# A change to a kernel

A Trainium2 kernel in raw Bass. Each change is traced through the code before it is run; then its result is given, and at the end why.

## The inputs

From the reference program:

~~~python
D_MODEL = 1024
BATCH = 1
SEQ = 256
DEPTH = 2
GRID_W = 64
CTX_LEN = 256
EPS = 1e-6
N_MOD = 6
HEAD_DIM = 64
N_Q_HEADS = 8
N_KV_HEADS = 2
Q_PER_KV = N_Q_HEADS // N_KV_HEADS
WINDOW = 128
ATTN_BLOCK = 128
BAND = 3 * ATTN_BLOCK
ROPE_BASE = 10000.0
FNET_GROUPS = 4
FNET_GROUP_DIM = 128
FNET_WIDTH = FNET_GROUPS * FNET_GROUP_DIM
HYENA_WIDTH = 512
HYENA_ORDER = 2
SHORT_CONV = 3
FILTER_EMB = 33
FILTER_BANDS = (FILTER_EMB - 1) // 2
FILTER_HIDDEN = 64
DECAY_TARGET = 1e-2
FAST_DECAY_PCT = 0.3
SLOW_DECAY_PCT = 1.5
ATTN_WIDTH = N_Q_HEADS * HEAD_DIM
KV_WIDTH = N_KV_HEADS * HEAD_DIM
N_BRANCHES = 3
Q_OFF = 0
K_OFF = Q_OFF + ATTN_WIDTH
V_OFF = K_OFF + KV_WIDTH
F_OFF = V_OFF + KV_WIDTH
H_OFF = F_OFF + FNET_WIDTH
G_OFF = H_OFF + (HYENA_ORDER + 1) * HYENA_WIDTH
IN_WIDTH = G_OFF + N_BRANCHES * D_MODEL
N_EXPERTS = 16
N_GROUPS = 4
EXPERTS_PER_GROUP = N_EXPERTS // N_GROUPS
TOP_K = 2
EXPERT_FF = 1024
EXPERT_BLOCK = 128
~~~

The reference program's inputs, by name, type and shape:

~~~text
x: float32 [1, 256, 1024]
c: float32 [1, 1024]
ctx: float32 [1, 256, 1024]
c_ctx: float32 [1024]
w_mod: float32 [2, 1024, 6144]
b_mod: float32 [2, 6144]
norm_mix: float32 [2, 1024]
norm_ffn: float32 [2, 1024]
w_in: float32 [2, 1024, 5888]
attn_sink: float32 [2, 8]
conv_w: float32 [2, 3, 1536]
conv_b: float32 [2, 1536]
filt_w1: float32 [2, 33, 64]
filt_b1: float32 [2, 64]
filt_freq: float32 [2, 64]
filt_w2: float32 [2, 64, 64]
filt_b2: float32 [2, 64]
filt_w3: float32 [2, 64, 2048]
hyena_bias: float32 [2, 2, 512]
w_branch_attn: float32 [2, 512, 1024]
w_branch_fnet: float32 [2, 512, 1024]
w_branch_hyena: float32 [2, 512, 1024]
w_out: float32 [2, 1024, 1024]
w_router: float32 [1024, 16]
b_router: float32 [16]
w_exp_gate: float32 [2, 16, 1024, 1024]
w_exp_up: float32 [2, 16, 1024, 1024]
w_exp_down: float32 [2, 16, 1024, 1024]
norm_final: float32 [1024]
~~~

## The kernel

This version passes the check below. Parts that the changes do not touch are left out, as marked.

~~~python
from contextlib import ExitStack
import concourse.bass as bass
from concourse import mybir
F32 = mybir.dt.float32
F32R = mybir.dt.float32r
I32 = mybir.dt.int32
ALU = mybir.AluOpType
ACT = mybir.ActivationFunctionType
AX = mybir.AxisListType
P = 128
D = 1024
KB = D // P
SEQ = 256
DEPTH = 2
HD = 64
# ... lines 16 to 20 left out
CH = 512
SLOT = KB * CH
# ... lines 23 to 25 left out
MOD_BANK = 7
EARLY_BANK = 5
UNIT = 4 * CH
PER_EXPERT = 12
# ... lines 30 to 35 stand in the diff
INV_2PI = 0.15915494309189535
PI = 3.1415925
C_ID, C_TRI, C_ONE = 0, 128, 256
C_DFT = 384
C_INV = C_DFT + 2 * 6 * P
C_ROPE = C_INV + 4 * SEQ
C_MASK = C_ROPE + 2 * 4 * HD
C_EXP = C_MASK + 2 * 512
C_END = C_EXP + 64
# ... lines 45 to 118 left out
    for br in range(3):
# ... lines 120 to 126 left out
        for half in range(2):
# ... lines 128 to 150 left out
    return "act" if name[0] == "fr" else "dve"
FILTER_STEPS = 8
GROUPS = [(l, part) for l in range(DEPTH) for part in range(3)]
# ... lines 154 to 162 stand in the diff
def hybrid_kernel(nc, A, out):
    jobs = [(("fc",), "dve")]
    for kind, *what in OPENING:
        if kind == "filter":
# ... lines 167 to 188 left out
        for br, (g, wb) in enumerate((("ga", "w_branch_attn"), ("gf", "w_branch_fnet"), ("gh", "w_branch_hyena"))):
# ... lines 190 to 210 left out
    with ctx:
        def sb(name, shape, dt=F32):
            return ctx.enter_context(nc.sbuf_tensor(name, shape, dt))
        def sem(name):
            return ctx.enter_context(nc.semaphore(name))
        bank = [ctx.enter_context(nc.psum_tensor(f"bank{i}", [P, 512], F32)) for i in range(8)]
# ... lines 217 to 223 left out
        work = sb("work", [P, 8192])
        mixed_at = -(-nc.sbuf_base // 32) * 32
        mixed = sb("mixed", [P, 7168])
        const = sb("const", [P, C_END])
        ident = const[:, C_ID:C_ID + P]
        tri = const[:, C_TRI:C_TRI + P]
# ... lines 230 to 235 stand in the diff
        M = 3 * SLOT
        def lent(a, n):
            return ring[:, M + a:M + a + n]
        z = lent(0, 6144).rearrange("p (t c n) -> p t c n", t=4, c=3)
# ... lines 240 to 254 left out
        pq = lent(11264, 1024).rearrange("p (i n) -> p i n", i=2)
# ... lines 256 to 262 left out
        rnorm = [[filt_abs[0][0][0][:, 1, :], mixed[:, 2560:3072]], [filt_abs[1][o][0][:, 1, :] for o in range(2)]]
        rcol = [mixed[:, at:at + 8].rearrange("p (o j) -> p o j", o=2) for at in (3300, 5120)]
        zero_i = mixed[:, 2240:2240 + ROWS_PER_PART].bitcast(I32)
        zeros = mixed[0:4, 5632:5632 + 3 * HY]
# ... lines 267 to 275 stand in the diff
        Yspec = work[:, 0:4096].rearrange("p (s b n) -> p s b n", s=2, b=4)
        hy_tmp = work[:, 4096:5120].rearrange("p (i n) -> p i n", i=2)
        rope_tmp = work[:, 4096:5120].rearrange("p (i n) -> p i n", i=2)
        krow = work[:, 5120:5632].rearrange("p (t n) -> p t n", t=4)
        conv_w = [mixed[:, at:at + 2048].rearrange("p (j n) -> p j n", j=4) for at in (5120, 3072)]
# ... lines 281 to 288 left out
        frow = mixed[:, 3072:5120].rearrange("p (t n) -> p t n", t=4)
        yfT = mixed[:, 5120:7168].rearrange("p (j n) -> p j n", j=4)
        branch_T = [yaT, yfT, yhT]
        xs = mixed[:, 0:2048].rearrange("p (i n) -> p i n", i=2)
        place = [mixed[:, at:at + 512].rearrange("p (t n) -> p t n", t=4) for at in (0, 3072)]
        slot_no = mixed[:, 512:640]
        silu = mixed[:, 4096:5120].rearrange("p (i n) -> p i n", i=2)
        hexp = mixed[:, 5120:6144].rearrange("p (i n) -> p i n", i=2)
# ... lines 297 to 310 left out
        unit_ride = [work[:, 6144:6144 + UNIT], work[:, 0:UNIT], work[:, UNIT:2 * UNIT]]
# ... lines 312 to 317 left out
        branch_hi = parts("branch_hi", [P, 4, 512], ring_at + 4 * (M + 4096))
        branch_lo = [parts(f"branch_lo{br}", [P, 4, 512], mixed_at + 4 * at) for br, at in enumerate((3072, 5120, 0))]
        mT_lo = parts("mT_lo", [P, 4, KB, P], ring_at + 4 * M)
        o_hi = parts("o_hi", [P, 4, 2 * CH], ring_at + 4 * (M + 8192))
        c_raw = sb("c_raw", [P, 2, KB])
        c_act = sb("c_act", [P, KB, 32])
        wr = sb("wr", [P, KB, NE])
        br_bc = sb("br_bc", [P, NE])
        sink = sb("sink", [P, DEPTH, NH])
        fcols = sb("fcols", [P, 3 * DEPTH + 1])
        fcol = fcols[:, 0:3 * DEPTH].rearrange("p (l i) -> p l i", l=DEPTH)
        frows = mixed[0:3 * DEPTH, 3072:3072 + P].rearrange("p (h n) -> p h n", h=2)
        frow_id = mixed[0:3 * DEPTH, 3200:3200 + 3 * DEPTH]
# ... lines 331 to 334 left out
        top, minus_top, row_sum, inv_row = (att[:, 1, i, :].rearrange("p (i g) -> p i g", g=2) for i in range(4))
# ... lines 336 to 339 left out
        idx_tok = sb("idx_tok", [P, 2, 4], I32)
# ... lines 341 to 359 left out
        small_loaded = sem("small_loaded")
        c_loaded = sem("c_loaded")
        c_ready = sem("c_ready")
# ... lines 363 to 368 stand in the diff
        act_took = sem("act_took")
        dve_took = sem("dve_took")
        dve_step = sem("dve_step")
        act_step = sem("act_step")
        mod_stored = sem("mod_stored")
# ... lines 374 to 384 left out
        four_loaded = sem("four_loaded")
# ... lines 386 to 427 left out
        xt_mm = sem("xt_mm")
# ... lines 429 to 435 left out
        ht_mm = sem("ht_mm")
# ... lines 437 to 446 left out
        over = [{n: sem(f"over{l}_{n}") for n in ("w", "idx", "xs", "xt", "xe", "gu", "s", "h", "ht", "he", "d", "ys",
# ... lines 448 to 455 left out
        def group_stage(g):
            at = 2048 if g else 4608
            return mixed[:, at:at + CH], mixed[:, at + CH:at + 2 * CH]
        def unit_at(u):
# ... lines 460 to 468 stand in the diff
        def expert_w(l, name, e, n):
            w = A[name]
            if isinstance(e, int):
                return w[l, e, :, n * CH:(n + 1) * CH].rearrange("(k p) n -> p k n", p=P)
            return w[l, bass.ds(e, 1), :, n * CH:(n + 1) * CH].rearrange("o (k p) n -> p (o k) n", p=P)
        def slot(s, cols=CH):
            return ring[:, s * SLOT:s * SLOT + KB * cols].rearrange("p (k n) -> p k n", k=KB)
# ... lines 476 to 483 stand in the diff
            return slice(at, at + 2 * cols), 2 * cols
        def high_of(key, q):
            return (o_hi if key[0] == "o" and key[2] == 1 else m_hi)[:, q, :]
        def raw(i):
            return ring[:, i * HALF:(i + 1) * HALF]
        EXPERT_CHUNKS = (("w_exp_gate", 0), ("w_exp_up", 0), ("w_exp_gate", 1), ("w_exp_up", 1),
                         ("w_exp_down", 0), ("w_exp_down", 1))
        EXPERT_W = ("w_exp_gate", "w_exp_up", "w_exp_down")
# ... lines 492 to 510 left out
        def _(sp):
# ... lines 512 to 515 left out
            def conv_weights(l, c):
                if c == 2:
                    sp.wait_ge(conv_done, 3 * T_BEFORE[l] + len(tokens_of(l)))
                w, loaded = conv_w[c % 2], convw_loaded[c % 2]
# ... lines 520 to 537 left out
            for u in range(KB):
                dst, loaded, _ = unit_at(u)
# ... lines 540 to 547 left out
            for l in range(DEPTH):
                until = layer_start[l + 1] if l + 1 < DEPTH else len(mix)
                while n < until:
                    key, src, last = mix[n]
                    s = slot_at[key][0]
                    if key[0] == "b":
                        dst = ring[:, s * SLOT:(s + 1) * SLOT].rearrange("p (k n) -> p k n", k=4)
                    else:
                        dst = slot(s, src.shape[-1])
                    k2 = dst.shape[1] // 2
                    for half in range(2):
                        wait_place(2 * s + half)
                        part = slice(half * k2, (half + 1) * k2)
# ... lines 561 to 570 left out
                    if key[0] == "in":
                        seqs = range(len(tokens_of(l)) // 2)
                        if key[2] == "x1":
                            sp.wait_ge(mm_done, DONE[("hT", l, 0, 0, 0)])
                            if l == 0:
                                sp.wait_ge(mod_stored, 64)
                                sp.wait_ge(zero_stored, 64)
                            conv_weights(l, 0)
                            for o in range(2):
                                sp.wait_ge(spec_stored[o], 16 * (l + 1))
# ... lines 581 to 594 left out
                def load(e, p):
                    i = position(e, p) % N_RAW
                    if isinstance(e, int) and e == 0 and p < N_RAW:
                        wait_place(i)
                        if i // 2 == 2:
# ... lines 600 to 606 stand in the diff
                        load(e, p)
                turn(0)
                turn(1)
                with sp.Fori(2, NE) as e:
# ... lines 611 to 616 left out
                sp.wait_ge(dve_took, TAKEN[("tot", l)])
                busiest = sp.value_load(most[0:1, 0:1], min_val=0, max_val=512)
                with sp.If(busiest > P):
                    sp.wait_ge(w_used, (l + 1) * PER_LAYER)
                    def load_all(e, done):
                        if done is not None:
                            sp.wait_ge(o["d"], done)
                        for c, (name, half) in enumerate(EXPERT_CHUNKS):
                            sp.dma_start(slot(c), expert_w(l, name, e, half)).then_inc(o["w"], 16)
# ... lines 626 to 639 left out
        def _(pool):
# ... lines 641 to 648 left out
            def bias_rows(g):
                l, part = GROUPS[g]
                bias, scale = group_stage(g)
                for j in range(4):
                    c = 4 * part + j
                    pool.dma_start(bias[32 * j:32 * (j + 1), :], A["b_mod"][l, c * CH:(c + 1) * CH].partition_broadcast(32))\
                        .then_inc(mod_bias_loaded, 16)
                    if j in SCALE_ROWS[part]:
                        norm_g = A["norm_ffn" if part else "norm_mix"][l, (c % 2) * CH:(c % 2 + 1) * CH]
                        pool.dma_start(scale[32 * j:32 * (j + 1), :], norm_g.partition_broadcast(32))\
                            .then_inc(mod_bias_loaded, 16)
            def store_group(g):
                l, part = GROUPS[g]
                pool.wait_ge(mod_made, g + 1)
                for j in range(4):
# ... lines 664 to 673 stand in the diff
            bias_rows(0)
            for dst, src in small:
                pool.dma_start(dst, src).then_inc(small_loaded, 16)
# ... lines 677 to 685 left out
            pool.wait_ge(mod_stored, 64)
            for seq, loaded in ((0, ab_loaded), (1, ab_second)):
                pool.dma_start(A_bc[:, seq, :], mod_dram[0, seq, 1, :].partition_broadcast(P)).then_inc(loaded, 16)
                pool.dma_start(B_bc[:, seq, :], mod_dram[0, seq, 0, :].partition_broadcast(P)).then_inc(loaded, 16)
# ... lines 690 to 693 left out
                                   made_spectra[l][:, o, :, :].rearrange("p b n -> p (b n)")).then_inc(spec_stored[o], 16)
            store_spectra(0)
            for l in range(DEPTH):
# ... lines 697 to 736 stand in the diff
                    if k == len(T) - 1:
                        pool.wait_ge(dve_took, TAKEN[("o", l, 1, T[-1])])
                        pool.dma_start(G_bc, rows_of(l, 5)).then_inc(g_loaded, 16)
                    pool.wait_ge(rows_ready, ROWS_AT[l, 1] + k + 1)
                    pool.dma_start(h2_of[l][tb * P:(tb + 1) * P, :], h2row[k]).then_inc(h2_stored[k % 2], 16)
# ... lines 742 to 744 left out
                pool.indirect_dma_start(xs[:, 1, :], None, h2_of[l][:, :],
                                        bass.IndirectOffsetOnAxis(ap=idx_over[:, 0:1], axis=0)).then_inc(xs_loaded[1], 16)
# ... lines 747 to 831 left out
        def _(act):
# ... lines 833 to 900 left out
            def filter_step(l, g):
                if g < 2:
                    rows = slice(0, 64 if g == 0 else P)
# ... lines 904 to 925 left out
            for l in range(DEPTH):
# ... lines 927 to 976 left out
                for tb in T:
# ... lines 978 to 980 left out
                    else:
                        nc.scalar.activation(qrow[:, tb, :].rearrange("p (j g d) -> p g j d", g=2, j=4),
                                             b[:, :].rearrange("p (g j d) -> p g j d", g=2, j=4), ACT.Copy,
                                             scale=HD ** -0.5).then_inc(act_took, 1)
# ... lines 985 to 988 left out
                for tb in range(4):
                    b = take(("in", l, "kv", tb))
                    nc.scalar.activation(krow[:, tb, :], b[:, 0:P], ACT.Copy)
                    nc.scalar.activation(vrow[:, tb, :], b[:, P:2 * P], ACT.Copy).then_inc(act_took, 1)
# ... lines 993 to 998 left out
                for k, tb in enumerate(T):
# ... lines 1000 to 1002 left out
                    nc.scalar.activation(frow[:, tb, :], b[:, :], ACT.Copy).then_inc(act_took, 1)
                for tb in range(4):
                    b = take(("kT", l, tb))
                    nc.scalar.activation(kT[:, tb * P:(tb + 1) * P], b[:, 0:P], ACT.Copy).then_inc(act_took, 1)
                for tb in T:
# ... lines 1008 to 1018 stand in the diff
                                act.wait_ge(conv_done, 3 * (T_BEFORE[l] + len(T)))
                            nc.scalar.activation(yfT[:, g - 1, s * SEQ:(s + 1) * SEQ], b[:, 0:SEQ], ACT.Copy)\
                                .then_inc(act_took, 1)
                pairs = head_pairs(l)
                pb = NH // NKV * T_BEFORE[l]
                for i in range(len(pairs) + 2):
# ... lines 1025 to 1031 left out
                    if i >= 2:
                        nk = 4 if pairs[i - 2][0] < 2 else 2
                        for g in range(NKV):
                            b = take(("pt", l, *pairs[i - 2], g))
                            nc.scalar.activation(PT[:, i % 2, g, 0:nk, :],
                                                 b[:, 0:nk * P].rearrange("p (k n) -> p k n", k=nk), ACT.Copy)\
                                .then_inc(act_took, 1)
                for tb in T:
                    b = take(("yhT", l, tb))
                    nc.scalar.activation(yhT[:, :, tb * P:(tb + 1) * P], b[:, :].rearrange("p (j n) -> p j n", j=4),
                                         ACT.Copy).then_inc(act_took, 1)
# ... lines 1043 to 1080 left out
                loaded = base_loads[l]
# ... lines 1082 to 1186 left out
        def _(dve):
            steps = [0]
            took = [0]
            def link(ins):
                steps[0] += 1
                ins.then_inc(dve_step, 1)
                dve.wait_ge(dve_step, steps[0])
            def take(name):
# ... lines 1195 to 1197 left out
                return bank[(DONE[name] - 1) % N_BANK]
            def TT(o, a, b, op):
                return nc.vector.tensor_tensor(o, a, b, op)
# ... lines 1201 to 1207 stand in the diff
                    link(ins)
                    at = slice(32 * SCALE_ROWS[part][0], 32 * (SCALE_ROWS[part][-1] + 1))
# ... lines 1210 to 1215 stand in the diff
                if l and n == 0:
                    b = bank[EARLY_BANK]
                h0, h1 = hid[l][rows, 0, :], hid[l][rows, 1, :]
                nc.vector.tensor_scalar(h0, b[rows, 0:SEQ], fcol[rows, l, 2 * n:2 * n + 1], fcol[rows, l, 1:2],
# ... lines 1220 to 1233 left out
            def taps(l, o):
                pm = filt_pm[l][o]
                dve.wait_ge(taps_loaded[l], 48)
                for sign in (1, 0):
                    for tt in range(2):
                        b = take(("f3", l, o, sign, tt))
                        TT(pm[:, sign, tt, :], b[:, :], decay[l][:, tt, :], ALU.mult).then_inc(dve_took, 1)
# ... lines 1241 to 1273 left out
            def inverse_rms(ph, at, nt, n=0):
                cols = slice(at, at + nt)
                s0, s1, s2, s3, s4 = (stat[:, i, cols] for i in range(5))
                dve.wait_ge(squared, SQUARES[ph] + at + nt)
# ... lines 1278 to 1290 left out
            def first_rows():
                yield
                dve.wait_ge(ab_loaded, 32)
                for tb in range(2):
                    modulated(hrow[:, tb, :], tb, tb)
                    yield
                    yield
            link(nc.vector.memset(side[0:64, :], 1.0))
            link(nc.vector.memset(side[64:P, :], -1.0))
            b = take(("fc",))
            nc.vector.tensor_copy(fcol, b[:, 0:3 * DEPTH].rearrange("p (i l) -> p l i", l=DEPTH)).then_inc(dve_took, 1)
            dve.wait_ge(dve_took, took[0])
            for kind, *what in OPENING:
                if kind == "filter":
# ... lines 1305 to 1366 left out
            def rotate(row, tb, nh, j):
                w = nh * HD
                cos = rope[:, tb, 2 * j, :].unsqueeze(1).broadcast_to([P, nh, HD])
                sin = rope[:, tb, 2 * j + 1, :].rearrange("p (a b i) -> p a b i", a=2, b=2)
# ... lines 1371 to 1385 left out
            for l in range(DEPTH):
# ... lines 1387 to 1423 left out
                if late_rows(l):
# ... lines 1425 to 1428 left out
                    low = split_low(("in", l, "x2"))
                    late_norm(l, low)
                    steps_of(low, 2)
                    low = split_low(("in", l, "q"))
# ... lines 1433 to 1437 left out
                    low = split_low(("in", l, "kv"))
# ... lines 1439 to 1442 left out
                    low = split_low(("in", l, "f"))
# ... lines 1444 to 1450 left out
                else:
# ... lines 1452 to 1455 left out
                    low = split_low(("in", l, "x2"))
# ... lines 1457 to 1461 left out
                    for c, name in ((1, "q"), (2, "kv")):
                        conv = convolve(c)
                        low = split_low(("in", l, name))
# ... lines 1465 to 1512 left out
                for o in range(2):
# ... lines 1514 to 1531 left out
                    for s in range(nt // 2):
                        for tt in range(2):
                            tb = 2 * s + tt
                            y = z[:, tb, 0, :]
                            link(TT(hy_tmp[:, tt, :], y, hy_bias[:, o, :], ALU.mult))
                            b = take(("c", l, o, s, tt))
                            TT(hy_tmp[:, tt, :], b[:, :], hy_tmp[:, tt, :], ALU.add).then_inc(dve_took, 1)
                            dve.wait_ge(dve_took, took[0])
# ... lines 1540 to 1555 stand in the diff
                        modulation(5)
                    low = split_low(("g", l, br + 1, 0) if br < 2 else ("o", l, 0))
                    for n in range(2):
# ... lines 1559 to 1563 left out
                        for tb in T:
# ... lines 1565 to 1568 left out
                            dve.wait_ge(act_took, TAKEN[g])
# ... lines 1570 to 1583 left out
                low = split_low(("o", l, 1))
# ... lines 1585 to 1610 left out
                before = rt[:, 15, 0:16]
# ... lines 1612 to 1614 left out
                def low(e, p):
# ... lines 1616 to 1725 left out
                def low_of(bk, hi, lo, half, par, made, out_sem, v):
                    dve.wait_ge(made, v)
                    part = slice(4 * half, 4 * half + 4)
# ... lines 1729 to 1782 left out
                if l + 1 < DEPTH:
                    low = split_low(("in", l + 1, "v"))
# ... lines 1785 to 1806 left out
        def _(pe):
            at = [0]
            def begin(*name):
                i = at[0]
                assert order[i] == name, (order[i], name)
                if i >= N_BANK:
                    old = order[i - N_BANK]
                    pe.wait_ge(act_took if taker[old] == "act" else dve_took, TAKEN[old])
                at[0] += 1
                return bank[i % N_BANK]
            def mm(o, a, b, first, last):
                return nc.tensor.matmul(o, a, b, start=first, stop=last)
# ... lines 1819 to 1821 left out
            def turn(dst, src, n):
                for j in range(n):
                    ins = nc.tensor.transpose(dst[:, j * P:(j + 1) * P], src[:, j * P:(j + 1) * P], ident)
                return ins
            unit = [0]
            def modulation():
                u = unit[0]
                unit[0] += 1
                g, k = u // KB, u % KB
                src, loaded, v = unit_at(u)
                if u == 0:
                    pe.wait_ge(c_ready, 1)
                if k == 0 and g:
                    pe.wait_ge(mod_made, g)
                pe.wait_ge(loaded, v)
                for j in range(4):
                    ins = nc.tensor.matmul(bank[MOD_BANK][32 * j:32 * (j + 1), :],
# ... lines 1839 to 1847 stand in the diff
                for sign in (1, 0):
                    for tt in range(2):
                        b = begin("f3", l, o, sign, tt)
                        mm(b[:, :], hid[l][:, 3 - sign, tt * P:(tt + 1) * P], w3[l][:, o, :], True, True).then_inc(mm_done, 1)
# ... lines 1852 to 1858 left out
            def tap_spectra(l, o):
                for k, (blk, sign) in enumerate(((FR0, 0), (FR1, 0), (FIZ, 1), (FI1, 1), (FRN, 0))):
                    if k == spread_at(l):
                        pe.wait_ge(norm_spread, 2 * l + o + 1)
                        b = begin("fr", l, o)
                        mm(b[:, :], ones, norm_at[l][o].rearrange("p j n -> p (j n)"), True, True).then_inc(mm_done, 1)
# ... lines 1865 to 1896 left out
            for l in range(DEPTH):
# ... lines 1898 to 1911 left out
                def part_products(b, lo, tb, key, q, last):
# ... lines 1913 to 1915 left out
                    for k in range(2):
                        kk = 2 * q + k
# ... lines 1918 to 1959 left out
                for tb in range(4):
                    if tb < 2:
                        pe.wait_ge(turned, 4 * l + 2 + tb + 1)
                    else:
                        pe.wait_ge(act_took, TAKEN[("in", l, "kv", tb)])
                    b = begin("kT", l, tb)
                    turn(b, krow[:, tb, :], 1).then_inc(mm_done, 1)
                for tb in T:
                    if tb < 2:
                        pe.wait_ge(turned, 4 * l + tb + 1)
                    else:
                        pe.wait_ge(act_took, TAKEN[("in", l, "q", tb)])
                    b = begin("qT", l, tb)
                    turn(b, qrow[:, tb, :], 4).then_inc(mm_done, 1)
                pe.wait_ge(four_loaded, 32 * (l + 1))
                pe.wait_ge(act_took, TAKEN[("in", l, "f", T[-1])])
                for s in range(nt // 2):
                    for g in range(5):
# ... lines 1978 to 1993 stand in the diff
                for i in range(len(pairs) + 3):
                    if i < len(pairs):
                        tb, j = pairs[i]
                        keys = slice(0, 512) if tb < 2 else slice(256, 512)
                        both = [begin("sc", l, tb, j, g) for g in range(NKV)]
                        for g, b in enumerate(both):
                            rows = slice(g * HD, (g + 1) * HD)
                            mm(b[:, 0:keys.stop - keys.start], qT[rows, j, tb * P:(tb + 1) * P], kT[rows, keys],
                               True, True).then_inc(mm_done, 1)
                    if 2 <= i < len(pairs) + 2:
                        tb, j = pairs[i - 2]
                        for g in range(NKV):
                            b = begin("pt", l, tb, j, g)
                            pe.wait_ge(sum_ready, 2 * (pb + i - 2) + g + 1)
                            turn(b, P_buf[:, (i - 2) % 3, g, :], 4 if tb < 2 else 2).then_inc(mm_done, 1)
                    if i >= 3:
                        tb, j = pairs[i - 3]
                        kb = range(4) if tb < 2 else range(2, 4)
                        pe.wait_ge(act_took, TAKEN[("pt", l, tb, j, 1)])
# ... lines 2013 to 2092 left out
                mm(b[:, 0:P], ones, tri, True, True).then_inc(mm_done, 1)
# ... lines 2094 to 2105 left out
                for i in (2, 3):
                    old = [n for n in order[:DONE[("tot", l)]] if (DONE[n] - 1) % N_BANK == i][-1]
                    pe.wait_ge(act_took if taker[old] == "act" else dve_took, TAKEN[old])
                pe.wait_ge(mod_made, UNITS_BEFORE[l + 2] // KB)
                Wb = l * PER_LAYER
                def turn_xs(e, par):
                    if isinstance(e, int):
                        pe.wait_ge(xs_loaded[par], 16 * ((NE // 2 - 1 + par) * l + e // 2 + par))
                    else:
# ... lines 2115 to 2121 stand in the diff
                    for half in range(2):
                        if half:
                            pe.wait_ge(placed, 2 * l + 2)
                            for k in range(nt):
                                ins = mm(bank[MOD_BANK][:, 0:1], place[1][:, k, :], tok_no[:, k:k + 1], k == 0, k == nt - 1)
# ... lines 2127 to 2142 stand in the diff
                    for k in range(2):
                        kk = 2 * (p % 4) + k
                        first = p % 4 == 0 and k == 0
# ... lines 2146 to 2158 left out
                def down(e, par, part):
# ... lines 2160 to 2162 left out
                    for p in (8 + 2 * part, 9 + 2 * part):
                        product((bank[0], bank[1]), hexpT_hi, hexpT_lo, e + 1, p, par)
                def turn_h(e):
                    for half in range(2):
# ... lines 2167 to 2173 stand in the diff
                turn_xs(1, 1)
                def expert(e, par, last=False):
                    gate_up(e, par)
                    down(e - 1, 1 - par, 0)
# ... lines 2178 to 2224 left out
def _constants():
# ... lines 2226 to 2229 left out
    const = np.zeros((128, C_END), f32)
# ... lines 2231 to 2236 left out
    cos, msin, alt = np.cos(ang), -np.sin(ang), (-1.0) ** t
# ... lines 2238 to 2254 left out
    for half, pos in ((0, t // 64), (1, t % 64)):
# ... lines 2256 to 2264 left out
    const[:, C_EXP:C_END] = np.tile(np.arange(16), 4)[None]
    an = 2 * np.pi * (np.outer(t, t) % 256) / 256
    ad = 2 * np.pi * (np.outer(p, p) % 128) / 128
    scale = 1.0 / math.sqrt(256 * 128)
    four = np.zeros((128, 1280))
# ... lines 2270 to 2273 left out
    tt = pos / f32(255)
# ... lines 2275 to 2304 left out
~~~

## The check

Each version is built for the chip and then run in the instruction-level simulator with its race detector on. The run must end, and the outputs must be finite and agree with the reference within bounds. A version can fail by a data race, a semaphore race, a deadlock, NaN or inf, wrong values, a read of memory that it has not written, or a refusal by the build. The simulator fills memory that was never written with NaN and refuses most reads of bytes that still belong to an earlier tile. The race detector takes semaphore waits and drains, with what follows from them, as order. Queue order serves between TensorE's matmuls and transposes, except in the row-tile case below; on another engine it does not order a compute instruction's write after an earlier compute instruction's read, whatever the distance. It also counts as data races, when nothing orders them, two engines on one PSUM bank and 32-partition quadrant, reads included; two matmuls from different row tiles of one tiling mode into one bank and quadrant; and two Pool instructions in which different Q7 cores both read or both write the same 16 partitions, the cores being counted from each operand's start partition. A wait on an engine's compute instruction covers its earlier compute instructions. Most reads of SBUF or PSUM bytes last written under another tensor's name are refused, padding included.

## Change 1, to the kernel above

~~~diff
--- before.py
+++ after.py
@@ -30,6 +30,7 @@
 PER_LAYER = PER_EXPERT * NE
 W_OFF = {"q": 0, "kv": 512, "f": 768, "v": 1280, "x1": 1792, "x2": 2304, "ga": 2816, "gf": 3840, "gh": 4864}
 ROWS_PER_PART = 64
+FREQ = SEQ // 2 + 1
 OVER_BLOCKS = [3, 1]
 MAGIC = 12582912.0
 TWO_PI = (6.28125, 0.0019350051879882812, 3.019915981956753e-07)
@@ -154,9 +155,22 @@
 SCALE_ROWS = [(2, 3), (), (0, 1)]
 BIAS_LOADS = [4 + len(SCALE_ROWS[part]) for _, part in GROUPS]
 UNITS_BEFORE = [0, KB, 5 * KB, 6 * KB]
-RIDES = [{(br, "g", k): 1 for br in range(3) for k in range(8)}
-         | {(br, "b", k): 1 for br in range(3) for k in (1, 3, 5)[:3 if br < 2 else 2]},
-         {(k // 8, "g", k % 8): 1 for k in range(2, 24, 3)}]
+RIDES = [{(0, "g", k) for k in range(8)}, set()]
+SUMS = [{(0, "b", 6): 2, (2, "g", 0): 3, (2, "b", 3): 4}, {(2, "g", 5): 5}]
+UNIT_ORDER = [[u for k in range(KB) for u in (KB + k, 2 * KB + k)] + list(range(3 * KB, 5 * KB)),
+              list(range(5 * KB, 6 * KB))]
+ADD_AT = [{(0, "first", 0): 16, (0, "g", 1): 17, (0, "g", 2): 18, (0, "g", 3): 19, (0, "low", 0): 20, (0, "b", 0): 21,
+           (0, "b", 1): 22, (0, "b", 2): 23,
+           (1, "first", 0): 24, (1, "first", 1): 25, (1, "g", 0): 26, (1, "g", 1): 27, (1, "g", 2): 28, (1, "g", 3): 29,
+           (1, "low", 0): 30, (1, "b", 0): 31,
+           (2, "g", 0): 32, (2, "g", 1): 33, (2, "g", 2): 34, (2, "g", 3): 35, (2, "low", 0): 36, (2, "b", 0): 37,
+           (2, "b", 1): 38, (2, "b", 2): 39},
+          {(0, "g", 1): 40, (0, "g", 3): 41, (0, "b", 1): 42, (1, "g", 1): 43, (1, "g", 3): 44, (1, "b", 1): 45,
+           (2, "g", 0): 46, (2, "g", 1): 47}]
+VECTORS = {2: 2, 3: 2, 4: 1, 5: 1}
+ADDED = {}
+for _u in range(2 * KB, 6 * KB):
+    ADDED[_u] = ADDED.get(_u - 1, 0) + VECTORS[_u // KB]
 OPENING = [("filter", 0, 0), ("unit", 0), ("unit", 1), ("filter", 0, 1), ("unit", 2), ("unit", 3), ("filter", 0, 2),
            ("filter", 0, 3), ("unit", 4), ("unit", 5), ("filter", 0, 4), ("filter", 0, 6), ("unit", 6), ("unit", 7),
            ("group", 0), ("filter", 0, 5), ("filter", 0, 7)]
@@ -230,6 +244,8 @@
         ones = const[:, C_ONE:C_ONE + P]
         dft = const[:, C_DFT:C_INV].rearrange("p (t b m) -> p t b m", t=2, b=6)
         inv = const[:, C_INV:C_ROPE].rearrange("p (b m) -> p b m", b=4)
+        picks = [const[:, at:at + by + 1:by]
+                 for at, by in ((C_ONE, C_MASK + SEQ - C_ONE), (C_TRI, C_ONE - C_TRI))]
         rope = const[:, C_ROPE:C_MASK].rearrange("p (t j d) -> p t j d", t=2, j=4)
         mask = const[:, C_MASK:C_EXP].rearrange("p (t k) -> p t k", t=2)
         expert_id = const[:, C_EXP:C_END].rearrange("p (t e) -> p t e", t=4)
@@ -267,9 +283,11 @@
         scale_shift = work[:, 0:4096].rearrange("p (s j n) -> p s j n", s=2, j=2)
         A_bc, B_bc = scale_shift[:, :, 0, :], scale_shift[:, :, 1, :]
         G_bc = work[:, 4096:6144].rearrange("p (s n) -> p s n", s=2)
+        unit_sums = {2: (work[:, 4096:6144], lent(6144, 2048)), 3: (work[:, 4096:6144], mixed[:, 3072:5120]),
+                     4: (mixed[:, 3072:5120],), 5: (x[:, 2:4, :].rearrange("p t n -> p (t n)"),)}
         hrow = work[:, 6144:8192].rearrange("p (i n) -> p i n", i=2)
         h2row = [hrow[:, 0, :], hrow[:, 1, :], mixed[:, 4096:5120], mixed[:, 5120:6144]]
-        four, four_d = work[:, 3072:4096], work[:, 5632:5888]
+        four, four_d = work[:, 3072:4096], work[:, 5632:6016]
         P_buf = work[:, 0:3120].rearrange("p (i g n) -> p i g n", i=3, g=2)
         PT = work[:, 3120:5168].rearrange("p (i g k n) -> p i g k n", i=2, g=2, k=4)
         stage = work[:, 0:3072].rearrange("p (i j n) -> p i j n", i=2, j=3)
@@ -363,6 +381,8 @@
         unit_loaded = [sem(f"unit_loaded{i}") for i in range(KB)]
         ride_loaded = [sem(f"ride_loaded{i}") for i in range(3)]
         unit_used = sem("unit_used")
+        unit_added = sem("unit_added")
+        mod_summed = sem("mod_summed")
         mod_bias_loaded = sem("mod_bias_loaded")
         mod_made = sem("mod_made")
         mm_done = sem("mm_done")
@@ -460,9 +480,9 @@
             if u < KB:
                 return unit_first[u], unit_loaded[u], 16
             l = 0 if u < UNITS_BEFORE[2] else 1
-            b = (u - UNITS_BEFORE[l + 1]) % 3
-            earlier = -(-(UNITS_BEFORE[2] - KB - b) // 3) if l else 0
-            return unit_ride[b], ride_loaded[b], 16 * (earlier + (u - UNITS_BEFORE[l + 1]) // 3 + 1)
+            i = UNIT_ORDER[l].index(u)
+            earlier = -(-(len(UNIT_ORDER[0]) - i % 3) // 3) if l else 0
+            return unit_ride[i % 3], ride_loaded[i % 3], 16 * (earlier + i // 3 + 1)
         def unit_src(u):
             l, part = GROUPS[u // KB]
             return A["w_mod"][l, :, part * UNIT:(part + 1) * UNIT].rearrange("(p k) n -> p k n", p=P)[:, u % KB, :]
@@ -476,8 +496,8 @@
         def quarter_w(l, name, e, q):
             rows = slice(2 * P * q, 2 * P * (q + 1))
             if isinstance(e, int):
-                return A[name][l, e, rows, :].rearrange("(p k) n -> p (k n)", k=2)
-            return A[name][l, bass.ds(e, 1), rows, :].rearrange("o (p k) n -> p (o k n)", k=2)
+                return A[name][l, e, rows, :].rearrange("(k p) n -> p k n", k=2)
+            return A[name][l, bass.ds(e, 1), rows, :].rearrange("o (k p) n -> p (o k) n", k=2)
         def quarter(key, q):
             cols = 256 if key[0] == "in" and key[2] == "kv" else CH
             at = slot_at[key][0] * SLOT + q * 2 * cols
@@ -600,7 +620,7 @@
                             sp.wait_ge(mm_done, DONE[("o", l, 1, tokens_of(l)[-1])])
                     else:
                         sp.wait_ge(lo_done, ready_at(e, p) + (l * PER_LAYER - N_RAW))
-                    sp.dma_start(raw(i), quarter_w(l, EXPERT_W[p // 4], e if p < 8 else e - 1, p % 4))\
+                    sp.dma_start(raw(i).rearrange("p (k n) -> p k n", k=2), quarter_w(l, EXPERT_W[p // 4], e if p < 8 else e - 1, p % 4))\
                         .then_inc(slot_loaded[i], 16)
                 def turn(e):
                     for p in range(turns(e)):
@@ -664,10 +684,15 @@
                     c = 4 * part + j
                     pool.dma_start(mod_dram[l, :, c // 2, (c % 2) * CH:(c % 2 + 1) * CH],
                                    group_stage(g)[0][32 * j:32 * j + 2, :]).then_inc(mod_stored, 16)
-            def load_unit(l, u):
+            def load_unit(l, i):
+                u = UNIT_ORDER[l][i]
                 dst, loaded, _ = unit_at(u)
-                if u >= UNITS_BEFORE[l + 1] + 3:
-                    pool.wait_ge(unit_used, u - 2)
+                if i >= 3:
+                    before = UNIT_ORDER[l][i - 3]
+                    if before < 2 * KB:
+                        pool.wait_ge(unit_used, before + 1)
+                    else:
+                        pool.wait_ge(unit_added, ADDED[before])
                 pool.dma_start(dst, unit_src(u)).then_inc(loaded, 16)
             pool.dma_start(x[:, 0:2, :], A["x"][0].rearrange("(t p) n -> p t n", p=P)).then_inc(x_loaded, 16)
             pool.dma_start(x[:, 2:4, :], A["ctx"][0].rearrange("(t p) n -> p t n", p=P)).then_inc(x_loaded, 16)
@@ -697,40 +722,41 @@
                 T = tokens_of(l)
                 Lb = NE * l
                 pool.wait_ge(mm_done, DONE[("hT", l, 0, 3, 1)])
-                pool.dma_start(four_d, A["k_four"][:, 1024:1280]).then_inc(four_loaded, 16)
+                pool.dma_start(four_d[:, 0:2 * P], A["k_four"][:, 1024:1280]).then_inc(four_loaded, 16)
                 pool.dma_start(four, A["k_four"][:, 0:1024]).then_inc(four_loaded, 16)
                 pool.wait_ge(conv_done, 3 * (T_BEFORE[l] + len(T)))
                 for o in range(2):
                     pool.wait_ge(spec_stored[o], 16 * (l + 1))
                 pool.dma_start(spectra.rearrange("p o b n -> p (o b n)"), spec_dram[l]).then_inc(spec_loaded, 16)
-                u0, u1 = UNITS_BEFORE[l + 1], UNITS_BEFORE[l + 2]
+                g0, g1 = UNITS_BEFORE[l + 1] // KB, UNITS_BEFORE[l + 2] // KB
                 pool.wait_ge(mm_done, DONE[("qT", l, T[-1])])
-                load_unit(l, u0)
+                load_unit(l, 0)
                 pool.wait_ge(mm_done, DONE[("fy", l, len(T) // 2 - 1, 3)])
                 pool.dma_start(hy_bias, A["hyena_bias"][l].partition_broadcast(P)).then_inc(bias_loaded, 16)
                 pool.wait_ge(mm_done, DONE[("pv", l, T[-1], NH // NKV - 1)])
-                bias_rows(u0 // KB)
+                bias_rows(g0)
                 pool.wait_ge(y_ready, 2 * (T_BEFORE[l] + len(T)))
                 pool.wait_ge(mm_done, DONE[("c", l, 1, len(T) // 2 - 1, 1)])
                 if l:
                     pool.dma_start(G_bc, rows_of(l, 2)).then_inc(g_loaded, 16)
-                for u in range(u0 + 1, u1):
-                    load_unit(l, u)
-                    if u > u0 + KB and u % KB == 2:
-                        store_group(u // KB - 1)
-                    if u > u0 + KB and u % KB == 3:
-                        pool.wait_ge(mod_stored, 64 * (u // KB))
-                        bias_rows(u // KB)
-                        if l == 0 and u // KB == 2:
+                store_at = {17: 1, 22: 2, 28: 3} if l == 0 else {}
+                for i in range(1, len(UNIT_ORDER[l])):
+                    load_unit(l, i)
+                    if i in store_at:
+                        store_group(store_at[i])
+                    if i - 1 in store_at:
+                        g = store_at[i - 1]
+                        pool.wait_ge(mod_stored, 64 * (g + 1))
+                        bias_rows(g + 1)
+                        if g == 3:
                             pool.dma_start(G_bc, rows_of(l, 2)).then_inc(g_loaded, 16)
                 pool.wait_ge(mm_done, DONE[("g", l, 2, 1, T[-1])])
                 x_src = A["x"][0] if l == 0 else x_dram
                 pool.dma_start(x[:, 0:2, :], x_src.rearrange("(t p) n -> p t n", p=P)).then_inc(x_loaded, 16)
                 if len(T) > 2:
                     pool.dma_start(x[:, 2:4, :], A["ctx"][0].rearrange("(t p) n -> p t n", p=P)).then_inc(x_loaded, 16)
-                pool.wait_ge(unit_used, u1)
-                store_group(u1 // KB - 1)
-                pool.wait_ge(mod_stored, 64 * (u1 // KB))
+                store_group(g1 - 1)
+                pool.wait_ge(mod_stored, 64 * g1)
                 pool.dma_start(B_bc, rows_of(l, 3)).then_inc(ab_loaded, 16)
                 pool.dma_start(A_bc, rows_of(l, 4)).then_inc(ab_loaded, 16)
                 for k, tb in enumerate(T):
@@ -1008,11 +1034,13 @@
                     b = take(("qT", l, tb))
                     nc.scalar.activation(qT[:, :, tb * P:(tb + 1) * P], b[:, :].rearrange("p (j n) -> p j n", j=4),
                                          ACT.Copy).then_inc(act_took, 1)
+                act.wait_ge(four_loaded, 32 * (l + 1))
+                nc.scalar.activation(four_d[:, 2 * P:3 * P], four_d[:, P:2 * P], ACT.Copy, scale=-1.0)
                 for s in range(len(T) // 2):
                     for g in range(5):
                         if g < 4:
                             b = take(("fp", l, s, g))
-                            nc.scalar.activation(pq[:, g % 2, :], b[:, :], ACT.Copy).then_inc(act_took, 1)
+                            nc.scalar.activation(pq[:, g % 2, 0:2 * FREQ], b[:, 0:2 * FREQ], ACT.Copy).then_inc(act_took, 1)
                         if g > 0:
                             b = take(("fy", l, s, g - 1))
                             if g == 1:
@@ -1201,7 +1229,10 @@
             def modulation(g):
                 part = GROUPS[g][1]
                 rows, scale = group_stage(g)
-                dve.wait_ge(unit_used, KB * (g + 1))
+                if g < 2:
+                    dve.wait_ge(unit_used, KB * (g + 1))
+                else:
+                    dve.wait_ge(mod_summed, g - 1)
                 dve.wait_ge(mod_bias_loaded, 16 * sum(BIAS_LOADS[:g + 1]))
                 ins = TT(rows, bank[MOD_BANK][:, :], rows, ALU.add)
                 if SCALE_ROWS[part]:
@@ -1210,6 +1241,25 @@
                     ins = nc.vector.scalar_tensor_tensor(out=rows[at, :], in0=rows[at, :], scalar=1.0,
                                                          in1=scale[at, :], op0=ALU.add, op1=ALU.mult)
                 ins.then_inc(mod_made, 1)
+            def add_unit(l, br, kind, q):
+                if (br, kind, q) not in ADD_AT[l]:
+                    return
+                u = ADD_AT[l][br, kind, q]
+                g, k = u // KB, u % KB
+                src, loaded, v = unit_at(u)
+                if u == 2 * KB:
+                    dve.wait_ge(c_ready, 1)
+                if k == 0 and g > 2:
+                    dve.wait_ge(mod_summed, g - 2)
+                dve.wait_ge(loaded, v)
+                for i, to in enumerate(unit_sums[g]):
+                    by = c_act[:, k, i:i + 1]
+                    if k == 0:
+                        ins = nc.vector.tensor_scalar(to, src, by, None, ALU.mult)
+                    else:
+                        dve.wait_ge(unit_added, ADDED[u - 1] - len(unit_sums[g]) + i + 1)
+                        ins = nc.vector.scalar_tensor_tensor(out=to, in0=src, scalar=by, in1=to, op0=ALU.mult, op1=ALU.add)
+                    ins.then_inc(unit_added, 1)
             def hidden_layer(l, n, beside=None):
                 rows = slice(0, 64 if n == 0 else P)
                 b = take(("fl", l, n + 1))
@@ -1540,16 +1590,21 @@
                             TT(y, hy_tmp[:, tt, :], z[:, tb, 1 + o, :], ALU.mult).then_inc(y_ready, 1)
                         dve.wait_ge(y_ready, 2 * T_BEFORE[l] + o * nt + 2 * (s + 1))
                 for br in range(3):
+                    for i in range(2):
+                        add_unit(l, br, "first", i)
                     for q, _ in enumerate(split_low(("g", l, br, 1))):
+                        add_unit(l, br, "g", q)
+                        if (l, br, q) == (0, 1, 1):
+                            modulation(2)
                         if (l, br, q) == (0, 2, 1):
                             modulation(3)
                     w = nt * P
                     dve.wait_ge(branch_high, 3 * l + br + 1)
                     TT(branch_lo[br][:, :, 0:w], branch_T[br][:, :, 0:w], branch_hi[:, :, 0:w].bitcast(F32),
                        ALU.subtract).then_inc(branch_low, 1)
+                    add_unit(l, br, "low", 0)
                     for q, _ in enumerate(split_low(("b", l, br))):
-                        if (l, br, q) == (0, 1, 0):
-                            modulation(2)
+                        add_unit(l, br, "b", q)
                     if (l, br) == (0, 0):
                         modulation(1)
                     if (l, br) == (1, 2):
@@ -1839,9 +1894,21 @@
                                            c_act[:, k, :], src[:, j * CH:(j + 1) * CH], start=k == 0, stop=k == KB - 1,
                                            tile_position=(0, 32 * j))
                 ins.then_inc(unit_used, 1)
+            def sum_units(g):
+                pe.wait_ge(mod_made, g)
+                pe.wait_ge(unit_added, ADDED[KB * g + KB - 1])
+                n = len(unit_sums[g])
+                for i, part in enumerate(unit_sums[g]):
+                    by = picks[i] if n > 1 else ones[:, 0:2]
+                    for j in range(4):
+                        ins = nc.tensor.matmul(bank[MOD_BANK][32 * j:32 * j + 2, :], by, part[:, j * CH:(j + 1) * CH],
+                                               start=i == 0, stop=i == n - 1, tile_position=(0, 32 * j))
+                ins.then_inc(mod_summed, 1)
             def ride(l, br, kind, at):
                 if (br, kind, at) in RIDES[l]:
                     modulation()
+                if (br, kind, at) in SUMS[l]:
+                    sum_units(SUMS[l][br, kind, at])
             def taps(l, o):
                 pe.wait_ge(hid_ready, l + 1)
                 pe.wait_ge(taps_loaded[l], 48)
@@ -1978,16 +2045,20 @@
                         if g < 4:
                             b = begin("fp", l, s, g)
                             for tt in range(2):
-                                ins = mm(b[:, :], frow[:, 2 * s + tt, g * P:(g + 1) * P],
-                                         four[:, tt * 512:(tt + 1) * 512], tt == 0, tt == 1)
+                                ins = mm(b[:, 0:2 * FREQ].rearrange("p (c n) -> p c n", c=2),
+                                         frow[:, 2 * s + tt, g * P:(g + 1) * P],
+                                         four[:, tt * 512:(tt + 1) * 512]
+                                         .rearrange("p (c n) -> p c n", c=2)[:, :, 0:FREQ], tt == 0, tt == 1)
                             ins.then_inc(mm_done, 1)
                         if g > 0:
                             pe.wait_ge(act_took, TAKEN[("fp", l, s, g - 1)])
                             b = begin("fy", l, s, g - 1)
-                            for j in range(2):
-                                ins = mm(b[:, 0:SEQ], four_d[:, j * P:(j + 1) * P],
-                                         pq[:, (g - 1) % 2, j * SEQ:(j + 1) * SEQ], j == 0, j == 1)
-                            ins.then_inc(mm_done, 1)
+                            cos, sin = pq[:, (g - 1) % 2, 0:FREQ], pq[:, (g - 1) % 2, FREQ:2 * FREQ]
+                            mm(b[:, 0:FREQ], four_d[:, 0:P], cos, True, False)
+                            mm(b[:, 0:FREQ], four_d[:, P:2 * P], sin, False, True)
+                            mm(b[:, FREQ:SEQ], four_d[:, 0:P], cos[:, FREQ - 2:0:-1], True, False)
+                            mm(b[:, FREQ:SEQ], four_d[:, 2 * P:3 * P], sin[:, FREQ - 2:0:-1], False, True)\
+                                .then_inc(mm_done, 1)
                 pairs = head_pairs(l)
                 pb = NH // NKV * T_BEFORE[l]
                 pe.wait_ge(act_took, TAKEN[("qT", l, T[-1])])
@@ -2115,7 +2186,7 @@
                         pe.wait_ge(xs_loaded[par], (e - par) * 8 + 16 * ((NE // 2 - 1 + par) * l + par))
                     pe.wait_ge(h_done, e * 2 + 2 * Lb)
                     for half in range(2):
-                        turn_rows_of(bank[2 + half], xs[:, par, half * 512:(half + 1) * 512]).then_inc(xt_mm, 1)
+                        turn(bank[2 + half], xs[:, par, half * 512:(half + 1) * 512], 4).then_inc(xt_mm, 1)
                 def place_first():
                     keep_busy(bank[2], 1)
                     pe.wait_ge(placed, 2 * l + 1)
@@ -2127,16 +2198,10 @@
                             ins.then_inc(second_mm, 1)
                         for j in range(4):
                             for k in range(nt):
-                                rows = h2row[k][:, half * 512:(half + 1) * 512]
-                                s4 = rows.rearrange("p (q i k) -> p q k i", q=2, k=2)
-                                ins = mm(bank[2 + half][:, j * P:(j + 1) * P], s4[:, j // 2, j % 2, :], place[0][:, k, :],
-                                         k == 0, k == nt - 1)
+                                kk = 4 * half + j
+                                ins = mm(bank[2 + half][:, j * P:(j + 1) * P], h2row[k][:, kk * P:(kk + 1) * P],
+                                         place[0][:, k, :], k == 0, k == nt - 1)
                         ins.then_inc(xt_mm, 1)
-                def turn_rows_of(dst, src):
-                    s4 = src.rearrange("p (q i k) -> p q k i", q=2, k=2)
-                    for j in range(4):
-                        ins = nc.tensor.transpose(dst[:, j * P:(j + 1) * P], s4[:, j // 2, j % 2, :], ident)
-                    return ins
                 def product(bk, hi, lo, e, p, par):
                     pe.wait_ge(lo_done, ready_at(e, p) + Wb)
                     i = position(e, p) % N_SPLIT
@@ -2167,7 +2232,7 @@
                         pe.wait_ge(h_done, e * 2 + (2 * Lb + half + 1))
                         if not (isinstance(e, int) and e == 0):
                             pe.wait_ge(ht_lo, e * 2 + (2 * Lb - 2 + half + 1))
-                        turn_rows_of(bank[6 + half], hexp[:, half, :]).then_inc(ht_mm, 1)
+                        turn(bank[6 + half], hexp[:, half, :], 4).then_inc(ht_mm, 1)
                 place_first()
                 gate_up(0, 0)
                 turn_h(0)
~~~

### Trace

1. The diff, hunk by hunk.
- Constants: `FREQ` = 129. `RIDES` shrinks to eight PE units. `SUMS`, `UNIT_ORDER`, `ADD_AT`, `VECTORS` and `ADDED` are new.
- Views: `picks` on `const`. `unit_sums` on work 4096:6144, ring M+6144:M+8192, mixed 3072:5120 and x blocks 2 and 3. `four_d` grows to work 5632:6016.
- Semaphores `unit_added` and `mod_summed`.
- `unit_at` and `load_unit` follow `UNIT_ORDER` in three slots.
- `quarter_w` and its DMA view change row order.
- Pool: `four_d` DMA sliced, stores and bias loads moved, the final `unit_used` wait dropped.
- ACT: negated sine block, shorter `pq` copy.
- `add_unit`, and the moved `modulation(2)` call.
- PE: `sum_units`, half-spectrum FNet products, plain `turn` for experts.

2. Unit counts. `UNIT_ORDER[0]` is 8,16,9,17,...,15,23, then 24..39, so 32 entries. Slots 0, 1, 2 take 11, 11 and 10 of them. For layer 1, `earlier` is ceil(32/3)=11, ceil(31/3)=11, ceil(30/3)=10, which matches. `ADDED` is 2 at unit 16, 16 at 23, 32 at 31, 40 at 39, 41 at 40 and 48 at 47.

3. Can a load overwrite an unread slot? Trip i=3 (unit 17) waits `unit_used` 9, set by unit 8. Trip i=4 (unit 10) waits `unit_added` 2, set by both adds of unit 16. Middle trip i=16 (unit 24) waits `ADDED[22]`=14. Last trip i=31 (unit 39) waits `ADDED[36]`=37. Every reload follows its slot's consumer, so each `ride_loaded` semaphore has one load in flight.

4. Do DVE, PE and Pool wait in a circle in branch 0? Unit 17 is index 3 and needs PE ride (0,"g",0). Unit 11 is index 6 and needs unit 17 added, at (0,"g",1). Unit 20 is index 9 and needs unit 11 used, at ride 3. Unit 23 is index 15, added at (0,"b",2), and needs unit 14 used, at ride 6; unit 14 is index 12 and needs unit 20, added earlier. Each dependence points backwards. `modulation(1)` then waits `unit_used` 16, from ride 7, and PE's `sum_units(2)` at (0,"b",6) waits `mod_made` 2 and `unit_added` 16, both reached before DVE enters branch 1.

5. Branches 1 and 2. Unit 24 waits `mod_summed` 1. Pool at i=17 loads unit 25, stores group 1 (`mod_made` 2), and at i=18 loads the bias of group 2, before `modulation(2)` at (1,"g",1) needs it. At i=22 the load waits for unit 27, added at (1,"g",1), and the store waits `mod_made` 3, made right after. At i=23 unit 31 waits for unit 28; it is added at (1,"b",0). PE sums group 3 at (2,"g",0), needing `unit_added` 32 and `mod_made` 3. DVE's unit 32 waits `mod_summed` 2. At i=28 unit 36 needs unit 33, and `store_group(3)` needs `modulation(3)`, just after unit 33 on DVE. Units 37..39 follow; `sum_units(4)` at (2,"b",3) needs 40. No cycle appears. The loop that calls `ride` at "b" indices is left out; old keys reached 5, and whether 6 occurs cannot be read.

6. Layer 1: unit 40 waits `mod_summed` 3, unit 43's load waits 41, and unit 47 at (2,"g",1) gives 48. PE at (2,"g",5) waits 48 and `mod_made` 5; `modulation(5)` waits `mod_summed` 4. The thresholds agree.

7. Who still uses the bytes of the sums? The first write to work 4096:6144 follows the load of unit 16, issued after Pool waited for "pv" (`PT`) and the last "c"; DVE has waited `y_ready` over `hy_tmp`. For mixed 3072:5120, `branch_lo[0]` is read by PE; DVE enters branch 1 only after taking the branch 0 "b" banks. Group 4 reuses these bytes after `mod_summed` 2. `G_bc` is now loaded after `mod_made` 4, past the sum of group 3. Apart from `slot(4)` in `load_all`, what else lies at ring M+6144:M+8192 is in omitted lines; the printed neighbours are `z` and `branch_hi`, ending at M+6144, and `o_hi`, starting at M+8192. For x blocks 2 and 3 in layer 1, the reload is skipped because `len(T)` is 2; any alias there is in omitted lines.

8. Same-engine order on DVE: unit 17, i=0 waits 2-2+0+1=1, and i=1 waits 2. The read-modify-write chain is closed. Later DVE writes over unit slots follow `mod_summed`, for which PE waited on the last add.

9. Does the sum compute the right rows? `picks[0]` takes columns 256 and 3712: one and mask column 256 of t=0. `picks[1]` takes columns 128 and 256: tri column 0 and one. The result is right if the mask is additive (a context key, 0) and tri is strict. Their builders are left out. Index 3712 lies below `C_END`=4544. For groups 4 and 5 only sequence 0 is needed. Each j owns one quadrant, with start at i=0 and accumulation at i=1, so `first_mm` in one quadrant leaves the others alone, as the Trainium skill's PSUM page states. DVE reads all 128 rows; for groups 2 to 4 the unused 30 per quadrant keep finite group 1 values under the same name. PE overwrites bank 7 only after `mod_made` g.

10. FNet: the first product has 2*129=258 columns, inside a bank. Output columns 129..255 mirror 127..1, and `cos[:, 127:0:-1]` gives 127 of them. Sine changes sign, supplied by the negated block. The second start clears bits only after the first group ended, so its finished data stays. Is the negated block ordered? ACT waits `four_loaded` 32(l+1) and writes it before the "fp" take on which PE waits. Other users of work 5888:6016 are not printed; `krow` ends at 5632 and `hrow` starts at 6144.

11. Experts: the weight row at (q,k,p) is 256q+128k+p = 128kk+p. The transpose block is j of half, kk=4*half+j, and `place_first` slices the same kk. `hexp` turns likewise. The SBUF side keeps `p k n` with p first, legal for DMA. Both the static and the dynamic form agree.

12. The removed `unit_used` wait is replaced by `store_group`'s `mod_made`, which follows `mod_summed` and all adds, so `A_bc` and `B_bc` may overwrite the slots.

13. No printed line yields a fault. The riskiest access is the DVE write of group 3's sum over mixed 3072:5120, closed by the takes of branch 0 and `mod_summed` 1. Leftover risk sits in omitted aliases (ring, x) and the picked constants. The forecast is a pass.

Verdict before the run: it passes the check (chance of passing: 77 in 100).

### Result

The version passed the check.

## Why change 1 passed

A near version was refused by the build:

~~~text
AssertionError: ran out of SBUF while allocating tensor idx_tok (dt.int32[128, 2, 4]); need 32B, have 0B (base=229344, top=229344)
  line 2369, in kernel: hybrid_kernel(nc, aps, out)
  line 357, in hybrid_kernel: idx_tok = sb("idx_tok", [P, 2, 4], I32)
  line 227, in sb: return ctx.enter_context(nc.sbuf_tensor(name, shape, dt))
~~~

From that version to this one:

~~~diff
--- before.py
+++ after.py
@@ -245,4 +245,6 @@
         dft = const[:, C_DFT:C_INV].rearrange("p (t b m) -> p t b m", t=2, b=6)
         inv = const[:, C_INV:C_ROPE].rearrange("p (b m) -> p b m", b=4)
+        picks = [const[:, at:at + by + 1:by]
+                 for at, by in ((C_ONE, C_MASK + SEQ - C_ONE), (C_TRI, C_ONE - C_TRI))]
         rope = const[:, C_ROPE:C_MASK].rearrange("p (t j d) -> p t j d", t=2, j=4)
         mask = const[:, C_MASK:C_EXP].rearrange("p (t k) -> p t k", t=2)
@@ -338,5 +340,4 @@
         c_raw = sb("c_raw", [P, 2, KB])
         c_act = sb("c_act", [P, KB, 32])
-        pick = sb("pick", [P, 2, 32])
         wr = sb("wr", [P, KB, NE])
         br_bc = sb("br_bc", [P, NE])
@@ -1345,7 +1346,4 @@
                     yield
                     yield
-            for i in range(2):
-                link(nc.vector.memset(pick[:, i, :], 0.0))
-                link(nc.vector.memset(pick[:, i, i:32:2], 1.0))
             link(nc.vector.memset(side[0:64, :], 1.0))
             link(nc.vector.memset(side[64:P, :], -1.0))
@@ -1902,7 +1900,7 @@
                 n = len(unit_sums[g])
                 for i, part in enumerate(unit_sums[g]):
-                    by = pick[:, i, :] if n > 1 else ones[:, 0:32]
+                    by = picks[i] if n > 1 else ones[:, 0:2]
                     for j in range(4):
-                        ins = nc.tensor.matmul(bank[MOD_BANK][32 * j:32 * (j + 1), :], by, part[:, j * CH:(j + 1) * CH],
+                        ins = nc.tensor.matmul(bank[MOD_BANK][32 * j:32 * j + 2, :], by, part[:, j * CH:(j + 1) * CH],
                                                start=i == 0, stop=i == n - 1, tile_position=(0, 32 * j))
                 ins.then_inc(mod_summed, 1)
~~~

The change had least room in SBUF. The near version added `pick = sb("pick", [P, 2, 32])`, 2 * 32 * 4 = 256 bytes per partition. The message shows allocation reaching `base=229344, top=229344` at `idx_tok`, which needed 32 bytes and had 0. The deciding rule, that tensors must fit below `top`, comes from the message.

This version allocates no selector. `picks` views columns of `const`: 256 and 3712 for the first, 128 and 256 for the second. Without the 256 bytes, the same point has 256 bytes free and 224 after `idx_tok`, and the passing build shows that the rest fitted. The new sums, the third block in `four_d` (the negated sine) and the selectors all borrow existing storage; only semaphores are new allocations.

The borrowed columns must act as (1, 0) and (0, 1). Two-column selectors write rows `32 * j:32 * j + 2`, the rows that `store_group` stores. `start=i == 0` opens each quadrant once and `i == 1` adds to it. By the Trainium skill's PSUM page, a `first_mm` clears bits only in its bank and quadrants, so the four values of j do not disturb one another. For groups 2 to 4 the other 30 rows per quadrant keep finite values from the group 1 products.

On a chip. No chip run of this version is shown, and a pass in the simulator leaves that open.

The trace in hindsight. The forecast was right. Steps 3 to 6 and 8 decided it: the reload thresholds, the order of branches and the chain on `unit_added` recount correctly, 14 at i=16, 37 at i=31 and 48 at unit 47.
Step 10 is false in "Other users of work 5888:6016 are not printed": `G_bc` and the sums of groups 2 and 3 are printed at work 4096:6144 and cover it. Pool's waits on "fy" and "pv" precede both the load of unit 16, and so the sums, and every `G_bc` load of the same layer.
Step 1 lists `picks` as a view on `const`, but the trace never weighed the room left in SBUF.
Left-out lines carried the ride index 6 in step 5, the ring and x aliases in step 7, and the mask and tri values in step 9. The pass settles these for the simulator only.

To carry over. When a change needs small constant operands in a kernel whose SBUF is nearly full, check whether they are new tensors or views of existing constants, and check that each borrowed column holds the needed value. For borrowed work space, list every printed view that covers it.
